# A change to a kernel

A Trainium2 kernel in raw Bass. Each change is traced through the code before it is run; then its result is given, and at the end why.

## The inputs

From the reference program:

~~~python
D_MODEL = 1024
BATCH = 1
SEQ = 512
DEPTH = 1
N_MEM = 256
HEAD_DIM = 64
ATTN_WIDTH = D_MODEL // 2
CONV_WIDTH = D_MODEL // 4
XATTN_WIDTH = D_MODEL // 4
N_ATTN_HEADS = ATTN_WIDTH // HEAD_DIM
N_XATTN_HEADS = 4
XATTN_HEAD_DIM = XATTN_WIDTH // N_XATTN_HEADS
MIX_WIDTH = ATTN_WIDTH + CONV_WIDTH + XATTN_WIDTH
IN_PROJ_WIDTH = 3 * ATTN_WIDTH + 3 * CONV_WIDTH + XATTN_WIDTH
DILATED_PATTERNS = ((128, 1), (512, 4), (2048, 16))
CONV_K = 3
D_FF = 4 * D_MODEL
ROPE_THETA = 10000.0
EPS = 1e-6
NEG_INF = -1e30
RWKV_HEADS = 6
RWKV_W = RWKV_HEADS * HEAD_DIM
D_DECAY_LORA = 64
D_AAA_LORA = 64
D_GATE_LORA = 128
RWKV_SPLITS = (RWKV_W, RWKV_W, RWKV_W, D_DECAY_LORA, D_AAA_LORA, D_GATE_LORA)
RWKV_COLS = sum(RWKV_SPLITS)
GN_EPS = 64e-5
NSA_Q_HEADS = 6
NSA_KV_GROUPS = 2
NSA_Q_PER_KV = NSA_Q_HEADS // NSA_KV_GROUPS
NSA_W = NSA_Q_HEADS * HEAD_DIM
NSA_KV_W = NSA_KV_GROUPS * HEAD_DIM
NSA_N_BRANCH = 3
NSA_COLS = sum(NSA_SPLITS)
CMP_LEN = 32
CMP_STRIDE = 16
def setup_inputs(seed=0):
    out = dict(first_inputs(seed))
    for name, value in second_inputs(seed + 1).items():
        if name != "x":
            out[name + "_2"] = value
    return out
def setup_inputs(seed=0):
    import zlib
    import numpy as np
    out = dict(_drawn_inputs(seed))
    spreads = {}
    factors = {'pre_mix_norm_2': 3.147,
     'post_mix_norm_2': 5.266,
     'pre_ffn_norm_2': 4.597,
     'post_ffn_norm_2': 24.05,
     'rw_a0_2': 2.955,
     'rw_k_k_2': 16.538,
     'rw_k_a_2': 3.401,
     'rw_gn_w_2': 33.123,
     'rw_gn_b_2': 39.367,
     'cmp_pe_k_2': 64.0,
     'cmp_pe_v_2': 55.75,
     's5_lam_re_2': 64.0,
     's5_lam_im_2': 34.024,
     's5_log_dt_2': 42.208,
     's5_b_re_2': 49.8,
     's5_b_im_2': 53.592,
     's5_c_re_2': 43.056,
     's5_c_im_2': 47.72,
     'conv_b_2': 4.562,
     'ple_norm_2': 43.455}
    for name, (base, spread) in spreads.items():
        noise = np.random.default_rng([zlib.crc32(name.encode()), seed]).standard_normal(out[name].shape)
        drawn = base * np.exp(spread * noise) if base else spread * noise
        out[name] = __import__('jax').numpy.asarray(drawn.astype(out[name].dtype))
    for name, factor in factors.items():
        out[name] = (out[name] * factor).astype(out[name].dtype)
    return out
~~~

## The kernel

This version passes the check below. Parts that the changes do not touch are left out, as marked.

~~~python
from contextlib import ExitStack, contextmanager
import numpy as np
import concourse.bass as bass
from concourse import mybir
F32 = mybir.dt.float32
F32R = mybir.dt.float32r
I32 = mybir.dt.int32
ALU = mybir.AluOpType
ACT = mybir.ActivationFunctionType
AX_X = mybir.AxisListType.X
P = 128
S = 512
TB = S // P
D = 1024
KD = D // P
NM = 256
HD = 64
# ... lines 18 to 25 left out
RW = 384
# ... lines 27 to 36 left out
def constants():
# ... lines 38 to 43 left out
    mult = ((rel >= 0) & (rel <= 128)) * 1 + ((rel >= 0) & (rel % 4 == 0)) * 1 + ((rel >= 0) & (rel % 16 == 0)) * 1
# ... lines 45 to 52 left out
    inv = (1e4 ** (-(np.arange(32) * 2.0 / HD)))[None, :].repeat(P, 0)
# ... lines 54 to 71 left out
        at = 0
# ... lines 73 to 77 left out
class Tally:
    def __init__(self, sem):
        self.sem, self.base, self.total = sem, 0, 0
    def inc(self, times=1):
        self.total += times
        return self.sem, 1
    def dma(self, times=1):
        self.total += 16 * times
        return self.sem, 16
    def at(self, n):
        return self.sem, self.base + n
    def dma_at(self, n):
        return self.sem, self.base + 16 * n
# ... lines 91 to 95 left out
class Kit:
    def __init__(self, nc, ctx, io):
        self.nc, self.ctx, self.io, self.tallies = nc, ctx, io, {}
# ... lines 99 to 102 left out
        self.vec_at, at = {}, 0
# ... lines 104 to 108 left out
    def phase(self):
        for t in self.tallies.values():
            t.base = t.total
# ... lines 112 to 117 left out
    def sem(self, name):
        if name not in self.tallies:
            self.tallies[name] = Tally(self.ctx.enter_context(self.nc.semaphore(name)))
        return self.tallies[name]
    def unique(self, name):
        self.buffers += 1
        return f"{name}_{self.buffers}"
# ... lines 125 to 133 left out
    io = k.io
# ... lines 135 to 192 left out
def hi_of_slab(k, act, j, n, loaded, size=SLAB):
# ... lines 194 to 215 left out
def halves(dst, src):
    if isinstance(dst, tuple):
        return [(dst[0], src[0:HD]), (dst[1], src[HD:P])]
    return [(dst, src)]
def turn_phase(k, banks, load=(), gain=None, stream=(), zero=()):
    nc = k.nc
    k.phase()
    loaded, turned = k.sem("turn_loaded"), k.sem("turned")
# ... lines 224 to 227 left out
        def _(sp):
            for dst, src in load:
                sp.dma_start(dst, src).then_inc(*loaded.dma())
            for g in stream:
                issue_slab(k, sp, g)
# ... lines 233 to 260 left out
        def _(dve):
            for z in zero:
                nc.vector.memset(z, 0.0).then_inc(*k.sem("halves_zeroed").inc())
            empty(dve, 0)
        @block.scalar
        def _(act):
            empty(act, 1)
def norm_phase(k, src, dst, gain, kt=KD, n=S, width=D, add=None, then=None, ahead=0):
# ... lines 269 to 274 left out
    with nc.sbuf_tensor(k.unique("sq"), [P, kt, n], F32) as sq, nc.sbuf_tensor(k.unique("std"), [P, 2, n], F32) as std, \
            nc.sbuf_tensor(k.unique("scaled"), [P, 2, n], F32) as tmp, nc.Block() as block:
# ... lines 277 to 291 left out
        def _(pe):
            for r in range(rounds):
                for i in range(kt):
                    pe.wait_ge(*sq_ready.at(r * kt + i + 1))
                    m = nc.tensor.matmul(k.pm[:, r, 0:n], k.ones, sq[:, i, :], start=i == 0, stop=i == kt - 1)
                m.then_inc(*sum_ready.inc())
# ... lines 298 to 316 left out
        def _(pool):
            for g in ahead:
                lo_of_slab(k, pool, g % 2, g // 2, slab_size(g))
            if add is not None:
                for i in range(kt):
                    pool.wait_ge(*scaled.at(i + 1))
                    nc.gpsimd.tensor_tensor(add[:, i, :], add[:, i, :], tmp[:, i % 2, :], ALU.add).then_inc(*added.inc())
# ... lines 324 to 333 left out
        block = ctx.enter_context(nc.Block())
# ... lines 335 to 360 left out
        def _(sp):
            if beside:
                beside.sync(sp)
            for g in range(g0 + 2, g0 + n + 2):
                issue_slab(k, sp, g)
# ... lines 366 to 407 left out
        def _(pool):
            for g in todo:
                lo_of_slab(k, pool, g % 2, g // 2, slab_size(g))
# ... lines 411 to 418 left out
def ffn1_phase(k, g0, x, y):
# ... lines 420 to 430 left out
    with ExitStack() as ctx:
        def sb(name, shape, dt=F32):
            return ctx.enter_context(nc.sbuf_tensor(k.unique(name), shape, dt))
# ... lines 434 to 436 left out
        block = ctx.enter_context(nc.Block())
# ... lines 438 to 559 left out
def ffn2_phase(k, g0, x, y):
# ... lines 561 to 573 left out
    with ExitStack() as ctx:
        def sb(name, shape, dt=F32):
            return ctx.enter_context(nc.sbuf_tensor(k.unique(name), shape, dt))
# ... lines 577 to 579 left out
        block = ctx.enter_context(nc.Block())
# ... lines 581 to 635 left out
        def _(act):
# ... lines 637 to 639 left out
            def turn(t, slot, n, times):
                for e in range(2):
# ... lines 642 to 646 left out
                    for c in range(2):
                        at = 2 * t + (NT2 * e + c)
                        nc.scalar.activation(cv[:, e, c, :], k.pl[:, 2 * e + c, :], ACT.Identity, scale=cw[:, 2, bass.ds(at, 1)],
                                             bias=cb[:, bass.ds(at, 1)]).then_inc(*tap2[e].inc(times))
# ... lines 651 to 705 left out
def attend(k, groups):
# ... lines 707 to 719 left out
    with nc.sbuf_tensor(k.unique("masked"), [P, 3, S], F32) as sm, nc.sbuf_tensor(k.unique("probs"), [P, 4, S], F32) as pr, \
            nc.sbuf_tensor(k.unique("probsT"), [P, 2, TB, P], F32) as pt, nc.sbuf_tensor(k.unique("rowneg"), [P, n], F32) as rn, \
            nc.sbuf_tensor(k.unique("rowsum"), [P, n], F32) as rs, nc.sbuf_tensor(k.unique("weight"), [P, n], F32) as wt, \
# ... lines 723 to 786 left out
                        nc.vector.tensor_tensor(wt[:, s:s + 1], wt[:, s:s + 1], u["gate"], ALU.mult).then_inc(*weight_steps.inc())
# ... lines 788 to 792 left out
        def _(pool):
            for s in range(0, n, 2):
                weigh(pool, s)
        @block.scalar
        def _(act):
            for t in range(n + LAG_V + 1):
                if t < n:
# ... lines 800 to 802 left out
                    nc.scalar.activation(pr[:, t % 4, 0:widths[t]], sm[:, t % 3, 0:widths[t]], ACT.Exp,
                                         bias=rn[:, t:t + 1], scale=-1.0, accum_out=rs[:, t:t + 1])\
# ... lines 805 to 825 left out
        step(nc.vector.scalar_tensor_tensor(out=y, in0=t, scalar=-C1, in1=ang, op0=ALU.mult, op1=ALU.add))
        step(nc.vector.scalar_tensor_tensor(out=y, in0=t, scalar=-C2, in1=y, op0=ALU.mult, op1=ALU.add))
        step(nc.vector.scalar_tensor_tensor(out=y, in0=t, scalar=-C3, in1=y, op0=ALU.mult, op1=ALU.add))
# ... lines 829 to 831 left out
class RopeAndConv:
    def __init__(self, k, ctx, qkv, z, out):
        def sb(name, shape, dt=F32):
            return ctx.enter_context(k.nc.sbuf_tensor(k.unique("rope_" + name), shape, dt))
        self.k, self.qkv, self.z, self.out = k, qkv, z, out
        self.posi, self.posf = sb("posi", [P, TB], I32), sb("posf", [P, TB])
        self.ang, self.angt, self.sc = sb("ang", [P, TB, 32]), sb("angt", [P, 2, TB, 32]), sb("sc", [P, 2, TB, 32])
        self.work = sb("work", [P, 2, S])
    def sync(self, sp):
        sp.dma_start(self.posi[:], self.k.io["positions"][0].rearrange("(b p) -> p b", p=P), allow_slow_non_contiguous=True)\
            .then_inc(*self.k.sem("pos_loaded").dma())
    def vector(self, dve):
        k, posf, ang, sc, steps = self.k, self.posf, self.ang, self.sc, self.k.sem("angle_steps")
        V, M = k.nc.vector, ALU.mult
        def st(i):
            i.then_inc(*steps.inc())
            dve.wait_ge(*steps.at(steps.total - steps.base))
# ... lines 849 to 853 left out
        self.angles_stand = steps.total - steps.base
# ... lines 855 to 858 left out
        for b in range(TB):
            sn = sc[:, 0, b].unsqueeze(1).broadcast_to([P, 16, 32])
            cs = sc[:, 1, b].unsqueeze(1).broadcast_to([P, 16, 32])
# ... lines 862 to 866 left out
            V.tensor_tensor(t1, t1, wb, ALU.subtract).then_inc(*steps.inc())
            st(V.tensor_tensor(t2, t2, wa, ALU.add))
# ... lines 869 to 874 left out
        for tap in (1, 0):
            n = S - 2 + tap
            for c in range(2):
                i = V.scalar_tensor_tensor(out=out[:, c, S - n:S], in0=cz[:, c, 0:n], scalar=cw[:, tap, c:c + 1],
                                           in1=out[:, c, S - n:S], op0=M, op1=ALU.add)
                st(i) if c else i.then_inc(*steps.inc())
        st(V.tensor_tensor(out, out, z[:, 0:2, :], M))
    def scalar(self, act, i):
        if i == 2:
            act.wait_ge(*self.k.sem("angle_steps").at(self.angles_stand))
            self.k.nc.scalar.activation(self.sc[:], self.sc[:], ACT.Sin).then_inc(*self.k.sem("sines_ready").inc())
    def tensor(self, pe, i):
        pass
def group_norm_phase(k, x, gain, groups):
    nc = k.nc
    k.phase()
    sq_ready, sum_ready, std_ready, rstd_ready, out = (k.sem("norm_" + s) for s in ("sq", "sum", "std", "rstd", "out"))
    with nc.sbuf_tensor(k.unique("sq"), [P, KD, S], F32) as sq, nc.sbuf_tensor(k.unique("std"), [P, len(groups), S], F32) as std, \
            nc.Block() as block:
        tiles = [i for lo, hi in groups for i in range(lo, hi)]
        @block.scalar
        def _(act):
            for i in tiles:
                nc.scalar.activation(sq[:, i, :], x[:, i, :], ACT.Square).then_inc(*sq_ready.inc())
            for g, (lo, hi) in enumerate(groups):
                act.wait_ge(*sum_ready.at(g + 1))
                nc.scalar.activation(std[:, g, :], k.pm[:, g, :], ACT.Sqrt, bias=k.eps[:, 0:1], scale=1.0 / (P * (hi - lo)))\
                    .then_inc(*std_ready.inc())
        @block.tensor
        def _(pe):
            for g, (lo, hi) in enumerate(groups):
                for i in range(lo, hi):
                    pe.wait_ge(*sq_ready.at(tiles.index(i) + 1))
                    m = nc.tensor.matmul(k.pm[:, g, :], k.ones, sq[:, i, :], start=i == lo, stop=i == hi - 1)
                m.then_inc(*sum_ready.inc())
        @block.vector
        def _(dve):
            for g, (lo, hi) in enumerate(groups):
                dve.wait_ge(*std_ready.at(g + 1))
                nc.vector.reciprocal(std[:, g, :], std[:, g, :]).then_inc(*rstd_ready.inc())
                dve.wait_ge(*rstd_ready.at(g + 1))
                for i in range(lo, hi):
                    nc.vector.scalar_tensor_tensor(out=x[:, i, :], in0=x[:, i, :], scalar=gain[:, i:i + 1], in1=std[:, g, :],
                                                   op0=ALU.mult, op1=ALU.mult).then_inc(*out.inc())
def rwkv_phases(k, z, out, spare):
    nc, io = k.nc, k.io
    ctx = ExitStack()
    with ctx:
        def sb(name, shape):
            return ctx.enter_context(nc.sbuf_tensor(k.unique("rw_" + name), shape, F32))
        kr = sb("kr", [P, 3, 2, S])
        lam = sb("lam", [P, 3, TB, 2])
        tm = sb("tm", [P, TB, 4, RW])
        bonus = sb("bonus", [P, TB, 6])
        gate = sb("gate", [P, TB, RW])
        bh, kh = sb("bh", [P, 3 * S]), sb("kh", [P, 3 * S])
        bhat, khat = (t[:].rearrange("p (i t) -> p i t", t=S) for t in (bh, kh))
        A = z[:].rearrange("p i t -> p (i t)")[:, 0:24 * P].rearrange("p (q t) -> p q t", t=P)
        rwkv_prepare(k, z, kr, bhat, khat, lam, bonus, gate)
        with ExitStack() as products:
            banks = []
            for n, src in enumerate((kr[:, :, 0, :], bhat, khat, z[:, 6:9, 1:S + 1])):
                for i in range(3):
# ... lines 938 to 944 stand in the diff
                @block.tensor
                def _(pe):
                    for q in range(24):
                        h, b = q // 4, q % 4
                        i, p = h // 2, HD * (h % 2)
                        rows, cols = slice(p, p + HD), slice(P * b, P * b + P)
                        if q >= 2:
# ... lines 952 to 958 left out
                def _(dve):
                    for q in range(24):
                        dve.wait_ge(*made.at(q + 1))
                        nc.vector.tensor_tensor(AT[:, q].rearrange("p a b -> p (a b)"), k.pl[:, 2 * (q % 2), P:4 * P], k.const("chunkmask"), ALU.mult)\
                            .then_inc(*masked.inc())
                        nc.vector.tensor_tensor(yx[:, q, 0], k.pl[:, 2 * (q % 2), 0:P], k.const("join1"), ALU.mult).then_inc(*masked.inc())
                        nc.vector.tensor_tensor(A[:, q], k.pl[:, 2 * (q % 2) + 1, 0:P], k.const("below"), ALU.mult).then_inc(*masked.inc())
            invert_phase(k, A, yx, bh[:, 0:8 * P].rearrange("p (a b c) -> p a b c", a=2, b=4))
            wT = z[:].rearrange("p i t -> p (i t)")[:, 24 * P:24 * P + 3 * S].rearrange("p (i t) -> p i t", t=S)
            u = spare.rearrange("p i t -> p (i t)").rearrange("p (b f) -> p b f", f=RW)
            av = bh[:].rearrange("p (b f) -> p b f", f=RW)
            k.phase()
            w_made, w_out, av_made, av_out, u_made, u_out = (k.sem(s) for s in ("rw_w_made", "rw_w_out", "rw_av_made", "rw_av_out", "rw_u_made", "rw_u_out"))
            with nc.Block() as block:
                @block.tensor
                def _(pe):
                    for b in range(TB):
# ... lines 976 to 979 left out
                        for h in range(6):
                            q, i, p = 4 * h + b, h // 2, HD * (h % 2)
                            m = nc.tensor.matmul(k.pl[p:p + HD, 0, P * i:P * i + P], tm[:, b, 0, HD * h:HD * h + HD], yx[:, q, 0, :], start=True, stop=True)
                        m.then_inc(*w_made.inc())
                        for h in range(6):
                            q = 4 * h + b
                            m = nc.tensor.matmul(k.pl[:, 1, HD * h:HD * h + HD], AT[:, q, 1, :], tm[:, b, 3, HD * h:HD * h + HD], start=True, stop=True)
                        m.then_inc(*av_made.inc())
                        pe.wait_ge(*av_out.at(b + 1))
                        for h in range(6):
                            q = 4 * h + b
                            m = nc.tensor.matmul(k.pl[:, 2, HD * h:HD * h + HD], yx[:, q, 0, :], av[:, b, HD * h:HD * h + HD], start=True, stop=True)
                        m.then_inc(*u_made.inc())
                @block.scalar
                def _(act):
                    for b in range(TB):
                        act.wait_ge(*w_made.at(b + 1))
                        nc.scalar.activation(wT[:, :, P * b:P * b + P], k.pl[:, 0, 0:3 * P].rearrange("p (i t) -> p i t", i=3), ACT.Copy).then_inc(*w_out.inc())
                        act.wait_ge(*u_made.at(b + 1))
                        nc.scalar.activation(u[:, b, :], k.pl[:, 2, 0:RW], ACT.Copy).then_inc(*u_out.inc())
                @block.vector
                def _(dve):
# ... lines 1002 to 1014 stand in the diff
                        cur = st[:, b % 2]
                        if b == 0:
                            pe.wait_ge(*zeroed.at(1))
                        else:
                            pe.wait_ge(*st_ready.at(b))
                        cols = slice(P * b, P * b + P)
                        for h in (0, 2, 4, 1, 3, 5):
                            i, p = h // 2, HD * (h % 2)
                            m = nc.tensor.matmul(k.pl[:, h % 2, HD * i:HD * i + HD], wT[p:p + HD, i, cols], cur[p:p + HD, i, :], start=True, stop=True)
                        m.then_inc(*ws_made.inc())
                        pe.wait_ge(*sa_ready.at(2 * b + 2))
                        if b < TB - 1:
                            for h in range(6):
                                i, p, hc = h // 2, HD * (h % 2), slice(HD * h, HD * h + HD)
                                nc.tensor.matmul(k.pl[p:p + HD, 2, HD * i:HD * i + HD], tm[:, b, 2, hc], tm[:, b, 3, hc], start=True, stop=False)
# ... lines 1030 to 1036 stand in the diff
                            nc.tensor.matmul(o, kr[p:p + HD, i, 1, cols], cur[p:p + HD, i, :], start=True, stop=False)
# ... lines 1038 to 1044 stand in the diff
                    nc.vector.memset(st[:, 0], 0.0).then_inc(*zeroed.inc())
                    dve.wait_ge(*zeroed.at(1))
                    for b in range(TB):
                        dve.wait_ge(*ws_made.at(b + 1))
# ... lines 1049 to 1056 stand in the diff
                            if b:
                                dve.wait_ge(*o_made.at(b))
                            nc.vector.tensor_tensor(tmp[:, 0], st[:, b % 2], k.pl[:, 2, 0:3 * HD].rearrange("p (i v) -> p i v", v=HD), ALU.add).then_inc(*st_sum.inc())
                            dve.wait_ge(*st_sum.at(2 * b + 1))
# ... lines 1061 to 1073 stand in the diff
    with ctx:
        def sb(name, shape):
            return ctx.enter_context(nc.sbuf_tensor(k.unique("rp_" + name), shape, F32))
        w2a2 = sb("w2a2", [P, RW])
        g2 = sb("g2", [P, RW])
        vec = k.vec("rw_w0_2", 15).rearrange("p (n i) -> p n i", i=3)
        la = sb("la", [P, S])
# ... lines 1081 to 1087 left out
        k.phase()
        loaded, lora, gates_made, sig, scan = (k.sem(s) for s in ("rp_loaded", "rp_lora", "rp_made", "rp_sig", "rp_scan"))
        step, astep, pstep = k.sem("rp_step"), k.sem("rp_act_step"), k.sem("rp_pe_step")
        r, kz = z[:, 0:3, 1:S + 1], z[:, 3:6, 1:S + 1]
        with nc.Block() as block:
            @block.sync
            def _(sp):
                sp.dma_start(w2a2[0:64], io["rw_w2_2"][0]).then_inc(*loaded.dma())
                sp.dma_start(w2a2[64:128], io["rw_a2_2"][0]).then_inc(*loaded.dma())
                sp.dma_start(g2[:], io["rw_g2_2"][0]).then_inc(*loaded.dma())
            @block.tensor
            def _(pe):
                pe.wait_ge(*loaded.dma_at(3))
# ... lines 1101 to 1111 left out
                for b in range(TB):
                    m = nc.tensor.matmul(k.pm[:, b, 0:RW], gl[:, P * b:P * b + P], g2[:], start=True, stop=True)
# ... lines 1114 to 1121 left out
            def _(act):
                nc.scalar.activation(la[0:64], z[0:64, 9, 1:S + 1], ACT.Tanh).then_inc(*lora.inc())
                nc.scalar.activation(la[64:128], z[64:128, 9, 1:S + 1], ACT.Copy).then_inc(*lora.inc())
                nc.scalar.activation(gl[:], z[:, 10, 1:S + 1], ACT.Sigmoid).then_inc(*lora.inc())
                act.wait_ge(*gates_made.at(1))
                for i in range(3):
                    nc.scalar.activation(ld[:, i, :], k.pl[:, i, :], ACT.Sigmoid, bias=vec[:, 0, i:i + 1]).then_inc(*sig.inc())
                for i in range(3):
                    nc.scalar.activation(a[:, i, :], k.pm[:, i, :], ACT.Sigmoid, bias=vec[:, 1, i:i + 1]).then_inc(*sig.inc())
                act.wait_ge(*pstep.at(1))
                act.wait_ge(*step.at(4))
                nc.scalar.activation(t1[:], k.pl[:, 0:3, :], ACT.Sqrt).then_inc(*astep.inc())
# ... lines 1134 to 1137 left out
                nc.scalar.activation(e[:], L[:], ACT.Exp, scale=-1.0).then_inc(*astep.inc())
# ... lines 1139 to 1143 left out
                nc.scalar.activation(gate[:, 0:2, :], k.pm[:, 0:2, 0:RW], ACT.Copy).then_inc(*astep.inc())
                nc.scalar.activation(gate[:, 2:4, :], k.pm[:, 2:4, 0:RW], ACT.Copy).then_inc(*astep.inc())
                act.wait_ge(*pstep.at(3))
                nc.scalar.activation(bonus[:].rearrange("p b h -> p (b h)"), k.pm[:, 0, 0:24], ACT.Copy).then_inc(*astep.inc())
            @block.vector
            def _(dve):
# ... lines 1150 to 1157 left out
                for i in range(3):
                    nc.vector.tensor_tensor_scan(L[:, i, :], k.const("first"), ld[:, i, :], 0.0, ALU.mult, ALU.add).then_inc(*scan.inc())
# ... lines 1160 to 1164 left out
                nc.vector.tensor_tensor(Lc, Lc, lm[:, :, 0:1].broadcast_to([P, 12, P]), ALU.subtract).then_inc(*k.sem("rp_L").inc())
# ... lines 1166 to 1168 left out
                nc.vector.reciprocal(t1[:], t1[:]).then_inc(*step.inc())
# ... lines 1170 to 1173 left out
                nc.vector.tensor_tensor(t1[:], L[:], ld[:], ALU.subtract).then_inc(*k.sem("rp_prev").inc())
# ... lines 1175 to 1178 left out
                for i in range(3):
                    nc.vector.tensor_scalar(kh[:, i, :], a[:, i, :], -1.0, vec[:, 3, i:i + 1], ALU.add, ALU.mult).then_inc(*step.inc())
                dve.wait_ge(*step.at(9))
                nc.vector.scalar_tensor_tensor(out=kh[:], in0=kh[:], scalar=1.0, in1=kz, op0=ALU.add, op1=ALU.mult).then_inc(*step.inc())
# ... lines 1183 to 1193 left out
def invert_phase(k, A, yx, tt):
    nc = k.nc
    k.phase()
    first, t_made, t_out, p_made, joined = (k.sem(s) for s in ("inv_first", "inv_t_made", "inv_t_out", "inv_p_made", "inv_joined"))
    with nc.Block() as block:
        sizes = [2, 4, 8, 16, 32, 64]
        rounds = [(b, g) for b in sizes for g in range(6)]
        def batch(t, g):
            return t[:, 4 * g:4 * g + 4]
        @block.vector
        def _(dve):
            j1t = k.const("join1T").unsqueeze(1).broadcast_to([P, 4, P])
            idb = k.ident.unsqueeze(1).broadcast_to([P, 4, P])
            for g in range(6):
                nc.vector.tensor_tensor(batch(yx, g)[:, :, 1], batch(A, g), j1t, ALU.mult).then_inc(*first.inc())
            for g in range(6):
                dve.wait_ge(*first.at(g + 1))
                for e in range(2):
                    nc.vector.tensor_tensor(batch(yx, g)[:, :, e], idb, batch(yx, g)[:, :, e], ALU.subtract).then_inc(*joined.inc())
            def out_t(n):
                b, g = rounds[n]
# ... lines 1215 to 1226 stand in the diff
                    out_t(n)
                if n:
                    out_p(n - 1)
        @block.tensor
        def _(pe):
            def first_product(n):
                b, g = rounds[n]
                pe.wait_ge(*joined.at(2 * g + 2 if b == 2 else 12 + n - 6 + 1))
                if n >= 2:
# ... lines 1236 to 1241 stand in the diff
                b, g = rounds[n]
                pe.wait_ge(*t_out.at(n + 1))
                if n >= 2:
# ... lines 1245 to 1250 stand in the diff
                    m = nc.tensor.matmul(bank[:, at + P:at + 2 * P], tt[:, n % 2, a], yx[:, q, 1], start=True, stop=True)
                m.then_inc(*p_made.inc())
            for n in range(len(rounds) + 1):
                if n < len(rounds):
# ... lines 1255 to 1305 stand in the diff
    return {name: dict(raw=sb("raw", [CMP_LEN // 2, P]), w1=sb("w1", [P, CMP_LEN // 2, P]), w2=sb("w2", [P, HD])) for name in "kv"}
def load_compress(k, sp, buffers):
    loaded = k.sem("cp_loaded")
    for name, b in buffers.items():
        sp.dma_start(b["raw"][:], k.io[f"cmp_pe_{name}_2"][0].rearrange("(l e) d -> l (e d)", e=2)).then_inc(*loaded.dma())
        w1 = k.io[f"cmp_w1_{name}_2"][0].rearrange("(l p) n -> p l n", p=P)
        for l in (0, CMP_LEN // 4):
            sp.dma_start(b["w1"][:, l:l + CMP_LEN // 4, :], w1[:, l:l + CMP_LEN // 4, :]).then_inc(*loaded.dma())
        sp.dma_start(b["w2"][:], k.io[f"cmp_w2_{name}_2"][0]).then_inc(*loaded.dma())
def compress_phase(k, buffers, kc, vc, kcmp, vcmp):
    nc = k.nc
    k.phase()
# ... lines 1318 to 1320 left out
    with nc.sbuf_tensor(k.unique("cp_pe"), [P, 2, L2], F32) as pe_t, nc.sbuf_tensor(k.unique("cp_win"), [P, 2, L2, 2, NC], F32) as win, \
            nc.sbuf_tensor(k.unique("cp_hid"), [P, 2, 2, NC], F32) as hid, nc.Block() as block:
        @block.tensor
        def _(pe):
            pe.wait_ge(*k.sem("cp_loaded").at(0))
            for n, b in enumerate(buffers.values()):
                nc.tensor.transpose(k.pm[:, n, 0:L2], b["raw"][:], k.ident[0:L2, 0:L2]).then_inc(*pe_turned.inc())
            for n, x in enumerate((kc, vc)):
# ... lines 1329 to 1331 left out
            for n, b in enumerate(buffers.values()):
# ... lines 1333 to 1336 left out
            for n, b in enumerate(buffers.values()):
# ... lines 1338 to 1345 left out
        def _(act):
            for n in range(2):
                act.wait_ge(*hid_made.at(n + 1))
                nc.scalar.activation(hid[:, n], k.pm[:, 2 + n, 0:2 * NC].rearrange("p (g n) -> p g n", g=2), ACT.Gelu_apprx_tanh).then_inc(*hid_out.inc())
        @block.vector
        def _(dve):
# ... lines 1352 to 1355 left out
            for n in range(2):
                dve.wait_ge(*doubled.at(n + 1))
                for odd in range(2):
                    r = slice(HD * odd, HD * odd + HD)
                    x = k.pl[r, 2 * n:2 * n + 2, :].rearrange("p g (n l e) -> p e l g n", e=2, l=CMP_STRIDE // 2)[:, odd]
                    for half in range(2):
                        lo = CMP_STRIDE // 2 * half
                        code = pe_t[r, n, lo:lo + CMP_STRIDE // 2].unsqueeze(2).unsqueeze(3).broadcast_to([HD, CMP_STRIDE // 2, 2, NC])
                        nc.vector.tensor_tensor(win[r, n, lo:lo + CMP_STRIDE // 2], x[:, :, :, half:half + NC], code, ALU.add).then_inc(*windows.inc())
# ... lines 1365 to 1368 left out
class S5:
    def __init__(self, k, ctx, spare):
        self.k = k
        def sb(name, shape):
            return ctx.enter_context(k.nc.sbuf_tensor(k.unique("s5_" + name), shape, F32))
        self.par = sb("par", [P, 16, 8])
        self.bt = sb("bt", [P, 2, 2, P])
        self.ct = sb("ct", [P, 2, 2, P])
        self.rot = [sb("rot", [P, 8, S]), spare]
    def work_buffers(self, ctx):
        def sb(name, shape):
            return ctx.enter_context(self.k.nc.sbuf_tensor(self.k.unique("s5_" + name), shape, F32))
# ... lines 1381 to 1385 left out
    def sync(self, sp):
        k, io = self.k, self.k.io
        loaded = k.sem("s5_loaded")
        for g in range(2):
            row = io["s5_log_dt_2"].rearrange("o (i g) -> g o i", g=2)[g]
            sp.dma_start(self.par[HD * g:HD * g + HD, 2, :], row.broadcast_to([HD, 8]), allow_slow_non_contiguous=True)\
                .then_inc(*loaded.dma())
        for n, name in enumerate(("s5_b_re_2", "s5_b_im_2")):
            for g in range(2):
                sp.dma_start(self.braw[HD * g:HD * g + HD, n], io[name][0].rearrange("(i g) p c -> g p i c", g=2)[g]).then_inc(*loaded.dma())
        for n, name in enumerate(("s5_c_re_2", "s5_c_im_2")):
            for g in range(2):
                sp.dma_start(self.craw[:, n, :, g, :], io[name][0].rearrange("(h q) c p -> (q c) h p", h=2)).then_inc(*loaded.dma())
    LOADS = 10
    def vector(self, dve):
        k, par, scs, rot, rt, pw = self.k, self.par, self.scs, self.rot, self.rt, self.pw
        braw, bx, craw, btmp, marks = self.braw, self.bx, self.craw, self.btmp, self.marks
        nc, step, loaded, sines, exps = k.nc, k.sem("s5_step"), k.sem("s5_loaded"), k.sem("s5_sines"), k.sem("s5_exps")
        turned, emptied = k.sem("s5_turned"), k.sem("s5_emptied")
        def st(i):
            i.then_inc(*step.inc())
            dve.wait_ge(*step.at(step.total - step.base))
        V = nc.vector
        M, Ad, Su = ALU.mult, ALU.add, ALU.subtract
# ... lines 1410 to 1481 left out
        step, sines, exps = k.sem("s5_step"), k.sem("s5_sines"), k.sem("s5_exps")
# ... lines 1483 to 1502 left out
def s5_phase(k, s5, u, out, z, mu, compress):
    nc = k.nc
    par, bt, ct, rot, dsk = s5.par, s5.bt, s5.ct, s5.rot, k.vec("s5_d_2")
    with ExitStack() as ctx:
        def sb(name, shape):
            return ctx.enter_context(nc.sbuf_tensor(k.unique("s5_" + name), shape, F32))
        bu = sb("bu", [P, 4, S])
        wg = sb("wglu", [P, 2, 2 * CW])
        before, keep = sb("before", [P, 2, S]), sb("keep", [P, 11])
# ... lines 1512 to 1521 left out
            def _(sp):
                sp.dma_start(wg[:], k.io["s5_w_glu_2"][0].rearrange("(h p) n -> p h n", p=P)).then_inc(*glu_loaded.dma())
                load_compress(k, sp, compress)
# ... lines 1525 to 1635 left out
def gate_phase(k, g0, x, out, e):
# ... lines 1637 to 1641 left out
    with nc.sbuf_tensor(k.unique("plg"), [P, 2, 2, S], F32) as ga, nc.sbuf_tensor(k.unique("x_hi"), [P, KD, S], F32R) as xh, \
            nc.sbuf_tensor(k.unique("x_lo"), [P, KD, S], F32R) as xl, nc.Block() as block:
        parts = (xh, xl)
        @block.sync
        def _(sp):
            for g in range(g0 + 2, g0 + 4):
                issue_slab(k, sp, g)
# ... lines 1649 to 1678 left out
        def _(dve):
            split_x(k, None, dve, x, parts, x_hi, x_lo)
            for i in range(4):
                t = slice(2 * i, 2 * i + 2)
                dve.wait_ge(*gate_ready.at(i + 1))
                nc.vector.tensor_tensor(e[:, t, :], e[:, t, :], ga[:, (g0 + i) % 2], ALU.mult).then_inc(*prod_ready.inc())
                dve.wait_ge(*prod_ready.at(i + 1))
                nc.vector.tensor_tensor(out[:, t, :], e[:, t, :], x[:, t, :], ALU.add).then_inc(*added.inc())
        @block.gpsimd
        def _(pool):
            for g in todo:
                lo_of_slab(k, pool, g % 2, g // 2)
def two_blocks(nc, io, out, probe=None):
# ... lines 1692 to 1694 left out
    ctx = ExitStack()
    with ctx:
        k = Kit(nc, ctx, io)
        def sb(name, shape, dt=F32):
            return ctx.enter_context(nc.sbuf_tensor(name, shape, dt))
# ... lines 1700 to 1702 left out
        k.eps = sb("eps", [P, 2])
        k.vecs = sb("vecs", [P, 3 * P])
        k.pl = ctx.enter_context(nc.psum_tensor("pl", [P, 4, 512], F32))
        k.pm = ctx.enter_context(nc.psum_tensor("pm", [P, 4, 512], F32))
# ... lines 1707 to 1718 left out
        with nc.sbuf_tensor(k.unique("rows"), [P, 3, P], F32) as rows, nc.Block() as block:
            @block.gpsimd
            def _(pool):
                nc.gpsimd.memset(k.eps[:, 0:1], EPS).then_inc(*eps_set.inc())
                nc.gpsimd.memset(k.eps[:, 1:2], GN_EPS).then_inc(*eps_set.inc())
                nc.gpsimd.memset(rows[:], 0.0).then_inc(*eps_set.inc())
            @block.sync
            def _(sp):
                sp.dma_start(k.tables[0][:], io["table"]).then_inc(*consts_loaded.dma())
                sp.wait_ge(*eps_set.at(3))
                for name, n in VECTORS:
# ... lines 1730 to 1733 left out
                    done = 0
# ... lines 1735 to 1740 left out
            def _(pe):
                pe.wait_ge(*consts_loaded.at(consts_loaded.total - consts_loaded.base))
                for r in range(3):
                    m = nc.tensor.transpose(k.pm[:, 0, P * r:P * r + P], rows[:, r, :], k.ident)
                m.then_inc(*rows_turned.inc())
            @block.vector
            def _(dve):
                dve.wait_ge(*rows_turned.at(1))
                nc.vector.tensor_copy(k.vecs[:], k.pm[:, 0, 0:3 * P]).then_inc(*rows_out.inc())
        splitting = ExitStack()
        splitting.enter_context(k.splitting())
        with nc.sbuf_tensor(k.unique("qkv"), [P, TB, 3 * AW], F32) as qkv, nc.sbuf_tensor(k.unique("cz6"), [P, 6, S], F32) as cz6, \
                nc.sbuf_tensor(k.unique("qx"), [P, 2, 2, S], F32) as qx, nc.sbuf_tensor(k.unique("kx"), [P, 2, NM], F32) as kx, \
                nc.sbuf_tensor(k.unique("vx"), [P, 2, XW], F32) as vx:
# ... lines 1755 to 1758 left out
            with nc.sbuf_tensor(k.unique("memT"), [P, KD, NM], F32) as memT:
                with nc.sbuf_tensor(k.unique("xin"), [P, TB, D], F32) as xin, nc.sbuf_tensor(k.unique("memin"), [P, 2, D], F32) as memin:
# ... lines 1761 to 1775 left out
            with nc.sbuf_tensor(k.unique("qT"), [P, 2, 4, S], F32) as qT, nc.sbuf_tensor(k.unique("kT"), [P, 4, S], F32) as kT:
# ... lines 1777 to 1793 left out
        with nc.sbuf_tensor(k.unique("yT"), [P, KD, S], F32) as yT:
# ... lines 1795 to 1801 left out
        with nc.sbuf_tensor(k.unique("z"), [P, 11, S + 1], F32) as z:
            with nc.sbuf_tensor(k.unique("q2"), [P, 2, 3, S], F32) as q2, nc.sbuf_tensor(k.unique("kv2"), [P, 4, S], F32) as kv2, \
                    nc.sbuf_tensor(k.unique("v2"), [P, TB, 256], F32) as v2, nc.sbuf_tensor(k.unique("u5"), [P, 2, S], F32) as u5, \
                    nc.sbuf_tensor(k.unique("gl2"), [P, TB, 18], F32) as gl2:
# ... lines 1806 to 1814 left out
                    def _(pool):
                        nc.gpsimd.memset(z[:, :, 0:1], 0.0).then_inc(*zeroed.inc())
                with nc.sbuf_tensor(k.unique("kcmp"), [P, NC], F32) as kcmp, nc.sbuf_tensor(k.unique("vcmp"), [NC, 2, HD], F32) as vcmp:
# ... lines 1818 to 1827 left out
                    with nc.sbuf_tensor(k.unique("nsa_table"), [P, k.widths[1]], F32) as k.tables[1]:
# ... lines 1829 to 1832 left out
                            def _(sp):
                                sp.dma_start(k.tables[1][:], io["nsa_table"]).then_inc(*table_loaded.dma())
                                sp.wait_ge(*table_loaded.dma_at(1))
                            @block.scalar
                            def _(act):
                                nc.scalar.activation(gl2[:], gl2[:], ACT.Sigmoid).then_inc(*sig.inc())
                            @block.vector
                            def _(dve):
                                dve.wait_ge(*sig.at(1))
                                c = gl2[:, 0, :].rearrange("p (h n) -> p h n", n=3)[:, :, 0]
                                nc.vector.tensor_scalar(c, c, k.const("anycmp"), None, ALU.mult).then_inc(*cut.inc())
# ... lines 1844 to 1862 left out
            with nc.sbuf_tensor(k.unique("y3"), [P, TB, RW], F32) as y3:
# ... lines 1864 to 1866 left out
        with k.splitting(), nc.sbuf_tensor(k.unique("yT2"), [P, KD, S], F32) as yT:
# ... lines 1868 to 1871 left out
            with nc.sbuf_tensor(k.unique("eT"), [P, KD, S], F32) as eT:
                with nc.sbuf_tensor(k.unique("pin"), [P, TB, PLE], F32) as pin, nc.sbuf_tensor(k.unique("pT"), [P, 2, S], F32) as pT:
# ... lines 1874 to 1880 left out
        with nc.sbuf_tensor(k.unique("xout"), [P, TB, D], F32) as xout:
# ... lines 1882 to 1890 left out
                def _(sp):
                    sp.dma_start(out[0].rearrange("(b p) d -> p b d", p=P), xout[:]).then_inc(*stored.dma())
                    sp.wait_ge(*stored.dma_at(1))
def ple_phase(k, pT, eT):
# ... lines 1895 to 1898 left out
    with nc.sbuf_tensor(k.unique("p_hi"), [P, 2, S], F32R) as ph, nc.sbuf_tensor(k.unique("p_lo"), [P, 2, S], F32R) as pl, \
# ... lines 1900 to 1902 left out
        def _(sp):
            issue_slab(k, sp, PLEW + 2)
# ... lines 1905 to 1928 left out
        def _(act):
            nc.scalar.activation(ph[:], pT[:], ACT.Copy).then_inc(*x_hi.inc())
            empty(act, 0)
        @block.vector
        def _(dve):
            dve.wait_ge(*x_hi.at(1))
            nc.vector.tensor_tensor(pl[:], pT[:], ph[:].bitcast(F32), ALU.subtract).then_inc(*x_lo.inc())
            empty(dve, 1)
# ... lines 1937 to 1943 left out
def kernel(**inputs):
# ... lines 1945 to 1949 left out
    arrays, io = {}, {}
    given = {name: _np.ascontiguousarray(inputs[name]) for name in _INS}
    given["table"], given["nsa_table"] = constants()[1]
    for name, a in given.items():
        arrays[f"in_{name}"] = a
        io[name] = nc.dram_tensor(f"in_{name}", a.shape, _mybir.dt.from_np(a.dtype), kind="ExternalInput").ap()
# ... lines 1956 to 1959 left out
~~~

## The check

Each version is built for the chip and then run in the instruction-level simulator with its race detector on. The run must end, and the outputs must be finite and agree with the reference within bounds. A version can fail by a data race, a semaphore race, a deadlock, NaN or inf, wrong values, a read of memory that it has not written, or a refusal by the build. The simulator fills memory that was never written with NaN and refuses most reads of bytes that still belong to an earlier tile.

## Change 1, to the kernel above

~~~diff
--- before.py
+++ after.py
@@ -938,7 +938,8 @@
                     banks.append(([src[:, i, P * b:P * b + P] for b in range(TB)], tm[:, :, n, P * i:P * i + P]))
             turn_phase(k, banks)
             AT = products.enter_context(nc.sbuf_tensor(k.unique("rw_AT"), [P, 24, 3, P], F32))
-            yx = products.enter_context(nc.sbuf_tensor(k.unique("rw_yx"), [P, 24, 2, P], F32))
+            inverses = ExitStack()
+            yx = inverses.enter_context(nc.sbuf_tensor(k.unique("rw_yx"), [P, 24, 2, P], F32))
             k.phase()
             made, masked = k.sem("rw_made"), k.sem("rw_masked")
             with nc.Block() as block:
@@ -1002,13 +1003,18 @@
                     for b in range(TB):
                         dve.wait_ge(*av_made.at(b + 1))
                         nc.vector.tensor_copy(av[:, b, :], k.pl[:, 1, 0:RW]).then_inc(*av_out.inc())
+            inverses.close()
             sa = kh[:, 0:2 * RW].rearrange("p (b f) -> p b f", f=RW)
             st = kh[:, 2 * RW:3 * RW].rearrange("p (b i v) -> p b i v", b=2, v=HD)
             tmp = kh[:, 3 * RW:4 * RW].rearrange("p (b i v) -> p b i v", b=2, v=HD)
             k.phase()
             ws_made, sa_ready, st_made, st_ready, o_made, o_out = (k.sem(s) for s in ("rw_ws_made", "rw_sa_ready", "rw_st_made", "rw_st_ready", "rw_o_made", "rw_o_out"))
             st_sum, zeroed = k.sem("rw_st_sum"), k.sem("rw_zeroed")
+            after = HeadNorm(k, products, out, tm, bonus, gate)
             with nc.Block() as block:
+                @block.sync
+                def _(sp):
+                    after.sync(sp)
                 @block.tensor
                 def _(pe):
                     for b in range(TB):
@@ -1030,7 +1036,7 @@
                                 m = nc.tensor.matmul(k.pl[p:p + HD, 2, HD * i:HD * i + HD], tm[:, b, 1, hc], sa[:, b % 2, hc], start=False, stop=True)
                             m.then_inc(*st_made.inc())
                         if b:
-                            pe.wait_ge(*o_out.at(2 * b))
+                            pe.wait_ge(*o_out.at(6 * b))
                         for h in (0, 2, 4, 1, 3, 5):
                             i, p, hc, q = h // 2, HD * (h % 2), slice(HD * h, HD * h + HD), 4 * h + b
                             o = k.pm[:, h % 2, HD * i:HD * i + HD]
@@ -1038,7 +1044,11 @@
                             nc.tensor.matmul(o, AT[:, q, 0, :], sa[:, b % 2, hc], start=False, stop=False)
                             m = nc.tensor.matmul(o, AT[:, q, 2, :], tm[:, b, 3, hc], start=False, stop=True)
                         m.then_inc(*o_made.inc())
-                def halves(t, b):
+                @block.gpsimd
+                def _(pool):
+                    for b in range(TB - 1):
+                        after.chunk(pool, nc.gpsimd, b, o_out)
+                def parities(t, b):
                     return t[:, b, :].rearrange("p (i e v) -> p e i v", e=2, v=HD)
                 @block.vector
                 def _(dve):
@@ -1049,8 +1059,8 @@
                         if b >= 2:
                             dve.wait_ge(*o_made.at(b - 1))
                         for e in range(2):
-                            nc.vector.scalar_tensor_tensor(out=halves(sa, b % 2)[:, e], in0=k.pl[:, e, 0:3 * HD].rearrange("p (i v) -> p i v", v=HD),
-                                                           scalar=-1.0, in1=halves(u, b)[:, e], op0=ALU.mult, op1=ALU.subtract)\
+                            nc.vector.scalar_tensor_tensor(out=parities(sa, b % 2)[:, e], in0=k.pl[:, e, 0:3 * HD].rearrange("p (i v) -> p i v", v=HD),
+                                                           scalar=-1.0, in1=parities(u, b)[:, e], op0=ALU.mult, op1=ALU.subtract)\
                                 .then_inc(*sa_ready.inc())
                         if b < TB - 1:
                             dve.wait_ge(*st_made.at(b + 1))
@@ -1061,13 +1071,14 @@
                             nc.vector.tensor_tensor(tmp[:, 1], tmp[:, 0], lam[:, :, b, 1].unsqueeze(2).broadcast_to([P, 3, HD]), ALU.mult).then_inc(*st_sum.inc())
                             dve.wait_ge(*st_sum.at(2 * b + 2))
                             nc.vector.tensor_tensor(st[:, (b + 1) % 2], tmp[:, 1], lam[:, :, b + 1, 0].unsqueeze(2).broadcast_to([P, 3, HD]), ALU.mult).then_inc(*st_ready.inc())
+                        if b:
+                            after.invert(dve, b - 1)
+                    after.chunk(dve, nc.vector, TB - 1, o_out)
                 @block.scalar
                 def _(act):
                     for b in range(TB):
                         act.wait_ge(*o_made.at(b + 1))
-                        for e in range(2):
-                            nc.scalar.activation(halves(out, b)[:, e], k.pm[:, e, 0:3 * HD].rearrange("p (i v) -> p i v", v=HD), ACT.Copy).then_inc(*o_out.inc())
-        rwkv_finish(k, out, tm, bonus, gate)
+                        after.scalar(act, b, lambda h: k.pm[:, h % 2, HD * (h // 2):HD * (h // 2) + HD], o_out)
 def rwkv_prepare(k, z, kr, bh, kh, lam, bonus, gate):
     nc, io = k.nc, k.io
     ctx = ExitStack()
@@ -1215,12 +1226,18 @@
                 dve.wait_ge(*t_made.at(n + 1))
                 if n >= 2:
                     dve.wait_ge(*p_made.at(n - 1))
+                if b == P // 2:
+                    nc.vector.tensor_copy(tt[0:b, n % 2, :, b:P], k.pm[0:b, n % 2, :].rearrange("p (a b) -> p a b", a=4)[:, :, b:P]).then_inc(*t_out.inc())
+                    return
                 m = k.const(f"join{b}").unsqueeze(1).broadcast_to([P, 4, P])
                 nc.vector.tensor_tensor(tt[:, n % 2], k.pm[:, n % 2, :].rearrange("p (a b) -> p a b", a=4), m, ALU.mult).then_inc(*t_out.inc())
             def out_p(n):
                 b, g = rounds[n]
                 dve.wait_ge(*p_made.at(n + 1))
-                v = batch(yx, g).rearrange("p (h a) e b -> p h a e b", h=2)
+                if b == P // 2:
+                    new = batch(yx, g)[0:b, :, 0, b:P]
+                    nc.vector.tensor_tensor(new, new, k.pl[0:b, 2 * (n % 2), 0:4 * b].rearrange("p (a b) -> p a b", a=4), ALU.subtract).then_inc(*joined.inc())
+                    return
                 nc.vector.tensor_tensor(batch(yx, g), batch(yx, g), k.pl[:, 2 * (n % 2):2 * (n % 2) + 2, :].rearrange("p h (a e b) -> p (h a) e b", e=2, a=2), ALU.subtract).then_inc(*joined.inc())
             for n in range(len(rounds) + 1):
                 if n < len(rounds):
@@ -1236,6 +1253,9 @@
                     pe.wait_ge(*t_out.at(n - 1))
                 for a in range(4):
                     q = 4 * g + a
+                    if b == P // 2:
+                        m = nc.tensor.matmul(k.pm[0:b, n % 2, P * a + b:P * a + P], A[:, q, 0:b], yx[:, q, 0, b:P], start=True, stop=True)
+                        continue
                     m = nc.tensor.matmul(k.pm[:, n % 2, P * a:P * a + P], A[:, q], yx[:, q, 0], start=True, stop=True)
                 m.then_inc(*t_made.inc())
             def second_product(n):
@@ -1245,6 +1265,9 @@
                     pe.wait_ge(*joined.at(12 + n - 1))
                 for a in range(4):
                     q = 4 * g + a
+                    if b == P // 2:
+                        m = nc.tensor.matmul(k.pl[0:b, 2 * (n % 2), b * a:b * a + b], yx[0:b, q, 1, 0:b], tt[0:b, n % 2, a, b:P], start=True, stop=True)
+                        continue
                     bank = k.pl[:, 2 * (n % 2) + a // 2, :]
                     at = 2 * P * (a % 2)
                     nc.tensor.matmul(bank[:, at:at + P], yx[:, q, 1], tt[:, n % 2, a], start=True, stop=True)
@@ -1255,51 +1278,56 @@
                     first_product(n)
                 if n:
                     second_product(n - 1)
-def rwkv_finish(k, o, tm, bonus, gate):
-    nc, io = k.nc, k.io
-    ctx = ExitStack()
-    with ctx:
-        gw = ctx.enter_context(nc.sbuf_tensor(k.unique("rf_gw"), [P, 2, RW], F32))
-        sq = ctx.enter_context(nc.sbuf_tensor(k.unique("rf_sq"), [P, TB * 6, HD], F32))
-        mean = ctx.enter_context(nc.sbuf_tensor(k.unique("rf_mean"), [P, 2, TB * 6], F32))
-        k.phase()
-        loaded, step, std = k.sem("rf_loaded"), k.sem("rf_step"), k.sem("rf_std")
-        with nc.Block() as block:
-            @block.sync
-            def _(sp):
-                for n, name in enumerate(("rw_gn_w_2", "rw_gn_b_2")):
-                    sp.dma_start(gw[:, n, :], io[name].broadcast_to([P, RW])).then_inc(*loaded.dma())
-            oh = o[:].rearrange("p b (h v) -> p (b h) v", v=HD)
-            def per_head(t):
-                return t.unsqueeze(2).broadcast_to([P, TB * 6, HD])
-            def per_channel(n):
-                return gw[:, n, :].unsqueeze(1).broadcast_to([P, TB, RW])
-            @block.vector
-            def _(dve):
-                def step_done(i):
-                    i.then_inc(*step.inc())
-                    dve.wait_ge(*step.at(step.total - step.base))
-                dve.wait_ge(*loaded.dma_at(2))
-                step_done(nc.vector.tensor_reduce(mean[:, 0, :], oh, AX_X, ALU.add))
-                step_done(nc.vector.tensor_scalar(mean[:, 0, :], mean[:, 0, :], 1.0 / HD, None, ALU.mult))
-                step_done(nc.vector.tensor_tensor(oh, oh, per_head(mean[:, 0, :]), ALU.subtract))
-                step_done(nc.vector.tensor_tensor(sq[:], oh, oh, ALU.mult))
-                step_done(nc.vector.tensor_reduce(mean[:, 1, :], sq[:], AX_X, ALU.add))
-                dve.wait_ge(*std.at(1))
-                step_done(nc.vector.reciprocal(mean[:, 1, :], mean[:, 1, :]))
-                step_done(nc.vector.tensor_tensor(oh, oh, per_head(mean[:, 1, :]), ALU.mult))
-                step_done(nc.vector.tensor_tensor(o[:], o[:], per_channel(0), ALU.mult))
-                step_done(nc.vector.tensor_tensor(o[:], o[:], per_channel(1), ALU.add))
-                vh = tm[:, :, 3, :].rearrange("p b (h v) -> p b h v", v=HD)
-                sqh = sq[:].rearrange("p (b h) v -> p b h v", b=TB)
-                for b in range(TB):
-                    step_done(nc.vector.tensor_tensor(sqh[:, b], vh[:, b], bonus[:, b, :].unsqueeze(2).broadcast_to([P, 6, HD]), ALU.mult))
-                step_done(nc.vector.tensor_tensor(oh, oh, sq[:], ALU.add))
-                step_done(nc.vector.tensor_tensor(o[:], o[:], gate[:], ALU.mult))
-            @block.scalar
-            def _(act):
-                act.wait_ge(*step.at(5))
-                nc.scalar.activation(mean[:, 1, :], mean[:, 1, :], ACT.Sqrt, bias=k.eps[:, 1:2], scale=1.0 / HD).then_inc(*std.inc())
+class HeadNorm:
+    def __init__(self, k, ctx, o, tm, bonus, gate):
+        def sb(name, shape):
+            return ctx.enter_context(k.nc.sbuf_tensor(k.unique("hn_" + name), shape, F32))
+        self.k, self.o, self.tm, self.bonus, self.gate = k, o, tm, bonus, gate
+        self.gw, self.sq, self.mean, self.extra = sb("gw", [P, 2, RW]), sb("sq", [P, 6, HD]), sb("mean", [P, TB, 2, 6]), sb("extra", [P, RW])
+        self.loaded, self.step, self.centred, self.var, self.std, self.inv = (k.sem("hn_" + s) for s in ("loaded", "step", "centred", "var", "std", "inv"))
+    def sync(self, sp):
+        for n, name in enumerate(("rw_gn_w_2", "rw_gn_b_2")):
+            sp.dma_start(self.gw[:, n, :], self.k.io[name].broadcast_to([P, RW])).then_inc(*self.loaded.dma())
+    def chunk(self, eng, ns, b, o_out):
+        step, mean = self.step, self.mean[:, b]
+        ob = self.o[:, b, :]
+        oh = ob.rearrange("p (h v) -> p h v", v=HD)
+        def done(i):
+            i.then_inc(*step.inc())
+            eng.wait_ge(*step.at(step.total - step.base))
+        def per_head(t):
+            return t.unsqueeze(2).broadcast_to([P, 6, HD])
+        if b == 0:
+            eng.wait_ge(*self.loaded.dma_at(2))
+        elif b == TB - 1:
+            eng.wait_ge(*step.at(step.total - step.base))
+        done(ns.tensor_tensor(self.extra[:].rearrange("p (h v) -> p h v", v=HD), self.tm[:, b, 3, :].rearrange("p (h v) -> p h v", v=HD),
+                              per_head(self.bonus[:, b, :]), ALU.mult))
+        eng.wait_ge(*o_out.at(6 * b + 6))
+        done(ns.tensor_scalar(mean[:, 0, :], mean[:, 0, :], 1.0 / HD, None, ALU.mult))
+        ns.tensor_tensor(oh, oh, per_head(mean[:, 0, :]), ALU.subtract).then_inc(*self.centred.inc())
+        if b == TB - 1:
+            self.invert(eng, b)
+        eng.wait_ge(*self.inv.at(b + 1))
+        done(ns.tensor_tensor(oh, oh, per_head(mean[:, 1, :]), ALU.mult))
+        done(ns.tensor_tensor(ob, ob, self.gw[:, 0, :], ALU.mult))
+        done(ns.tensor_tensor(ob, ob, self.gw[:, 1, :], ALU.add))
+        done(ns.tensor_tensor(ob, ob, self.extra[:], ALU.add))
+        done(ns.tensor_tensor(ob, ob, self.gate[:, b, :], ALU.mult))
+    def scalar(self, act, b, source, o_out):
+        nc, mean = self.k.nc, self.mean[:, b]
+        oh = self.o[:, b, :].rearrange("p (h v) -> p h v", v=HD)
+        for h in range(6):
+            nc.scalar.activation(oh[:, h], source(h), ACT.Copy, accum_out=mean[:, 0, h:h + 1]).then_inc(*o_out.inc())
+        act.wait_ge(*self.centred.at(b + 1))
+        for h in range(6):
+            nc.scalar.activation(self.sq[:, h], oh[:, h], ACT.Square, accum_out=mean[:, 1, h:h + 1]).then_inc(*self.var.inc())
+        act.wait_ge(*self.var.at(6 * b + 6))
+        nc.scalar.activation(mean[:, 1, :], mean[:, 1, :], ACT.Sqrt, bias=self.k.eps[:, 1:2], scale=1.0 / HD).then_inc(*self.std.inc())
+    def invert(self, dve, b):
+        dve.wait_ge(*self.std.at(b + 1))
+        v = self.mean[:, b, 1, :]
+        self.k.nc.vector.reciprocal(v, v).then_inc(*self.inv.inc())
 def compress_buffers(k, ctx):
     def sb(name, shape):
         return ctx.enter_context(k.nc.sbuf_tensor(k.unique("cp_" + name), shape, F32))
~~~

### Trace

1. Hunks in order.
 - `yx` moves to `inverses`, a stack nested inside `products`.
 - `inverses.close()` comes before the scan block. `HeadNorm` allocates `gw`, `sq`, `mean`, `extra` and six `hn_` semaphores, and a sync body loads `gw`.
 - The PE wait on `o_out` becomes `6 * b`.
 - A gpsimd body runs chunks 0 to 2, and `halves` becomes `parities`.
 - DVE gains `invert(dve, b - 1)` and chunk 3. ACT now copies head by head with `accum_out`.
 - `out_t`, `out_p`, `first_product` and `second_product` get a b = 64 form on parts of `pm`, `pl`, `tt`, `yx`.
 - `rwkv_finish` is replaced by the class.

2. Lifetime of `yx`. It is entered directly above `AT` and is on top when closed. Its last readers are the w and u matmuls of the preceding block. The scan block reads `AT`, `wT`, `tm`, `kr`, `sa`, `st`, and no printed line of it names `yx`. The freed size is 24*2*128*4 = 24576 bytes. The new buffers need 3072 + 1536 + 192 + 1536 = 6336 bytes, so the peak does not rise here. `gw` is written by DMA in the next Block, after the block holding the `yx` readers has ended.

3. b = 64 in the inversion: which quadrant is wanted? In the final product, `u[t]` sums `yx[s, t] * av[s]`, so a causal form needs s <= t and `yx[..., 0]` is upper. `A` is masked with `below`, and `yx[..., 1]` starts from `A` times `join1T`, so it is lower. The last join then fills rows 0:64, columns 64:128. The constants themselves are in left-out lines, but this orientation follows from the uses.

4. First product: `A[:, q, 0:b]` has K=128, M=64, and `yx[:, q, 0, b:P]` has N=64. The result is exactly rows 0:64, columns 64:128 of the old product. For a=3 it lands in columns 448:512 of bank `n % 2`, in range. The copy takes [64,4,64] into `tt[0:64, n%2, :, 64:128]`. The mask would be all ones on that quadrant, since that join spans the two halves.

5. Second product: the old T is zero outside rows 0:64, so contracting over partitions 0:64 loses nothing. Old output rows 64:128 use `yx[0:64, q, 1, 64:128]`, zero for a lower matrix. The new output is `pl[0:64, 2*(n%2), 64a:64a+64]`, at most column 256. `out_p` reads those 256 columns as [64,4,64] and subtracts into `yx[0:64, :, 0, 64:128]`. Every byte read was written.

6. Is the missing update of `yx[..., 1]` read later? Rounds for b = 64 are n = 30 to 35, one per g, and each g reads its own batch. Round 30 reads batch 0, last joined in round 24. Later phases index `yx[:, q, 0, :]` only. That closes it.

7. Inversion counts. The early returns still increment `t_out` and `joined` once. The PE branches use `continue` inside the a loop, leaving `m` as the a=3 matmul, and `then_inc` follows. At n=30, `first_product` waits joined 37 = 12 + 25, which is round 24. `second_product` waits 41, which is round 28, the last user of the same `pl` banks. In `out_t(30)`, p_made 29 covers the reader of `tt[:, 0]` from round 28. The four starts in one bank are single-matmul groups on disjoint columns. By the Trainium skill's page on PSUM a start clears bits and not data, so earlier results stand.

8. ACT chunk. The head source `k.pm[:, h % 2, HD * (h // 2)...]` matches the PE output address. Each b gives six `o_out` increments: 6, 12, 18, 24. PE at b=1 waits 6, at b=3 waits 18, before it overwrites banks 0 and 1 of `pm`. The bank conflict question closes on `pe.wait_ge(*o_out.at(6 * b))`.

9. Pool chunk 0. It waits for both `gw` loads (32), makes `extra`, waits `o_out` 6, and scales `mean[:, 0]` with a wait. Then it subtracts and increments `centred`. This subtract has no immediate self-wait. Is the next multiply on `oh` ordered? It waits inv 1, which needs std 1, which needs var 6, whose squares wait centred 1. So the subtract has completed and the squares have read. GpSimd operands are `o`, `tm`, `bonus`, `gw`, `gate`, `mean`, `extra`, all SBUF; no PSUM operand appears.

10. `mean[:, b, 1]`: six squares write columns, ACT waits var 6b+6, Sqrt works in place, DVE waits std, reciprocal in place, Pool waits inv. `sq` is rewritten by ACT only after `var` from the previous b, and nobody reads it. `mean` has a separate slice per b.

11. Can the engines block each other? DVE b=1 issues `sa`, the state update, then `invert(0)`, which needs std 1. That needs o_made 1 and Pool chunk 0, neither dependent on DVE b=2. DVE b=2 ends with `invert(1)`: it needs o_made 2 (PE waits `o_out` 6) and centred 2, after Pool has received inv 1. DVE b=3 emits both `sa` halves (sa_ready 8) before `invert(2)`, whose std 3 needs o_made 3. Pool chunk 2 then finishes on inv 3. PE b=3 needs `o_out` 18, which ACT gives before waiting centred 3. No cycle.

12. Chunk 3 on DVE and the shared `step`. Each chunk makes 1 + 1 + 5 = 7 increments, so Pool ends at 21. The gpsimd body precedes the vector body, so `step.total - step.base` is 21 for DVE's first wait. Were bodies traced otherwise, the number would differ; the opening block reads `consts_loaded.total` in its PE body after its sync body, which fits tracing in written order. DVE then counts 22 to 28 with Pool silent. `extra` is reused and `gw` read only after 21, with the load wait inherited through Pool.

13. `centred` has two incrementers: Pool makes 1 to 3, DVE makes 4 only after step 21. ACT's wait for 4 cannot be met by others. DVE's `invert(eng, 3)` waits std 4: ACT copies after o_made 4, squares after centred 4, then Sqrt. inv 4 follows.

14. Values. Sum over 64 is scaled by 1/HD, centred, squared and summed. Sqrt uses scale 1/HD and `k.eps[:, 1:2]`, then the reciprocal. Weight, bias, `v * bonus` and gate follow in the old order. `accum_out` per head is the attend idiom on single columns; here with Copy and Square. The Trainium skill's ScalarE tables page says the accumulator output works the same whichever table is read.

15. Weighing. No fault was found. The riskiest new access is DVE's takeover of `extra` and `step` from Pool, closed by `eng.wait_ge(*step.at(step.total - step.base))` at 21. Remaining doubt lies in the left-out constants and in how block bodies are traced. The forecast is a pass.

Verdict before the run: it passes the check (chance of passing: 85 in 100).

### Result

The version passed the check.

## Why change 1 passed

A near version deadlocked:

~~~text
DeadlockException: Deadlock detected!
simulate(): machine quiescent with 53 timeline(s) still parked — deadlock:
  core 0 I-9496: parked on SemWait { wait: SyncWait { sync_type: semaphore, id: 217, ant_name: Some("rw_sa_ready"), wait_mode: sem_ge_imm, wait_value: Some(6), wait_reg: None }, receive_overhead_ns: 29 }
  core 0 I-9578: parked on SemWait { wait: SyncWait { sync_type: semaphore, id: 228, ant_name: Some("hn_std"), wait_mode: sem_ge_imm, wait_value: Some(1), wait_reg: None }, receive_overhead_ns: 7 }
[cut]
~~~

From that version to this one:

~~~diff
--- before.py
+++ after.py
@@ -1045,4 +1045,8 @@
                             m = nc.tensor.matmul(o, AT[:, q, 2, :], tm[:, b, 3, hc], start=False, stop=True)
                         m.then_inc(*o_made.inc())
+                @block.gpsimd
+                def _(pool):
+                    for b in range(TB - 1):
+                        after.chunk(pool, nc.gpsimd, b, o_out)
                 def parities(t, b):
                     return t[:, b, :].rearrange("p (i e v) -> p e i v", e=2, v=HD)
@@ -1071,8 +1075,4 @@
                             after.invert(dve, b - 1)
                     after.chunk(dve, nc.vector, TB - 1, o_out)
-                @block.gpsimd
-                def _(pool):
-                    for b in range(TB - 1):
-                        after.chunk(pool, nc.gpsimd, b, o_out)
                 @block.scalar
                 def _(act):
~~~

The `step` semaphore is shared by two engines, and its targets are Python numbers fixed when each body is traced: `eng.wait_ge(*step.at(step.total - step.base))`. Each `chunk` makes 7 `done` increments. With `@block.gpsimd` written before `@block.vector`, Pool takes 1 to 21. DVE's last chunk first waits for 21, then counts 22 to 28, so each target is reached by the increments it was meant for, and `extra` is handed over safely.

The near version puts the gpsimd body after the vector body. DVE's chunk then gets opening target 0 and steps 1 to 7, and Pool's chunks get 8 to 28. Pool's first `done` raises `step` to 1 and waits for 8. The missing 7 come from DVE's chunk 3, which follows `after.invert(dve, 0)`. That waits `hn_std` 1, which needs ACT's squares, which need `centred` 1 from Pool.

The message fits: the wait on `hn_std` for 1 is `invert` with b = 0, and `rw_sa_ready` for 6 is PE's `2 * b + 2` at b = 2, whose DVE half never comes. Pool's own wait is not in the printed part, so that link is read from the code. The deciding rule, that targets follow written body order, comes from the code and is borne out by the run.

On a chip. No chip run of this version is shown, and a pass in the simulator leaves that open.

The trace in hindsight. The forecast was right. Step 12 decided it: 7 increments per chunk, Pool at 21, DVE 22 to 28, dependent on the gpsimd body preceding the vector body. Step 11 adds the b = 0 chain through `invert`, which is where the near version stops. Step 12 inferred tracing in written order; the near version's deadlock confirms it. Step 3 rested on left-out constants, step 4 on an inferred all-ones mask, and step 14 on accumulator behaviour; the pass settles these within the check's bounds, for the simulator only.

To carry over. When two engines' bodies share a semaphore whose wait targets come from a running Python total, trace the bodies in written order and check that the engine expected to increment first is also written first.
